# A change to a kernel

A Trainium2 kernel in Tile. Each change is traced through the code before it is run; then its result is given, and at the end why.

## The inputs

From the reference program:

~~~python
D_MODEL = 2048
BATCH = 1
SEQ = 1024
DEPTH = 1
DEC_BATCH = 8
DEC_SEQ = 16
PAST_LEN = 1024
CHUNK = 64
Q_BLOCK = 128
D_MIX = D_MODEL
D_POOL = D_MIX // 2
POOL_WINDOWS = (2, 4, 8, 16)
N_POOL_GROUPS = len(POOL_WINDOWS)
POOL_GROUP = D_POOL // N_POOL_GROUPS
POOL_HIST = max(POOL_WINDOWS) - 1
N_HEADS = 8
D_NOPE = 128
D_ROPE = 64
D_V = 128
D_MLA = N_HEADS * D_V
Q_RANK = D_MODEL // 4
KV_RANK = D_MODEL // 8
D_PLE = 256
ROPE_THETA = 10000.0
EPS = 1e-6
ATTN_SCALE = (D_NOPE + D_ROPE) ** -0.5
NEG_INF = -1e30
D_IN = 2 * D_POOL + Q_RANK + KV_RANK + D_ROPE + D_MLA
SPLIT_IDX = (D_POOL, 2 * D_POOL, 2 * D_POOL + Q_RANK, 2 * D_POOL + Q_RANK + KV_RANK,
             2 * D_POOL + Q_RANK + KV_RANK + D_ROPE)
kernel_name = 'hymba_pool_mla_streaming_step'
_drawn_inputs = setup_inputs
def setup_inputs(seed: int = 0) -> dict:
    key = jax.random.key(seed)
    ks = jax.random.split(key, 32)
    f32 = jnp.float32
    def nrm(k, shape, scale=1.0):
        return jax.random.normal(k, shape, f32) * scale
    def gain(k, n):
        return 1.0 + 0.1 * jax.random.normal(k, (DEPTH, n), f32)
    return {
        'x_prompt': nrm(ks[0], (BATCH, SEQ, D_MODEL)),
        'x_sample': nrm(ks[1], (DEC_BATCH, DEC_SEQ, D_MODEL)),
        'cache_ckv': nrm(ks[2], (DEPTH, DEC_BATCH, PAST_LEN, KV_RANK)),
        'cache_krope': nrm(ks[3], (DEPTH, DEC_BATCH, PAST_LEN, D_ROPE)),
        'state_pool': nrm(ks[4], (DEPTH, DEC_BATCH, POOL_HIST, D_POOL)),
        'p_prompt': nrm(ks[5], (DEPTH, BATCH, SEQ, D_PLE)),
        'p_sample': nrm(ks[6], (DEPTH, DEC_BATCH, DEC_SEQ, D_PLE)),
        'norm_g': gain(ks[7], D_MODEL),
        'w_in': nrm(ks[8], (DEPTH, D_MODEL, D_IN), D_MODEL ** -0.5),
        'q_norm_g': gain(ks[9], Q_RANK),
        'w_uq': nrm(ks[10], (DEPTH, Q_RANK, N_HEADS * (D_NOPE + D_ROPE)), Q_RANK ** -0.5),
        'kv_norm_g': gain(ks[11], KV_RANK),
        'w_ukv': nrm(ks[12], (DEPTH, KV_RANK, N_HEADS * (D_NOPE + D_V)), KV_RANK ** -0.5),
        'q_nope_g': gain(ks[13], D_NOPE),
        'q_rope_g': gain(ks[14], D_ROPE),
        'k_nope_g': gain(ks[15], D_NOPE),
        'k_rope_g': gain(ks[16], D_ROPE),
        'w_pool': nrm(ks[17], (DEPTH, N_POOL_GROUPS, POOL_GROUP, POOL_GROUP), POOL_GROUP ** -0.5),
        'pool_scale': gain(ks[18], D_POOL),
        'w_out': nrm(ks[19], (DEPTH, D_MIX, D_MODEL), D_MIX ** -0.5),
        'ple_norm_g': gain(ks[20], D_MODEL),
        'w_ple_gate': nrm(ks[21], (DEPTH, D_MODEL, D_MODEL), D_MODEL ** -0.5),
        'b_ple_gate': nrm(ks[22], (DEPTH, D_MODEL), 0.01),
        'w_ple': nrm(ks[23], (DEPTH, D_PLE, D_MODEL), D_PLE ** -0.5),
    }
def setup_inputs(seed=0):
    import zlib
    import numpy as np
    out = dict(_drawn_inputs(seed))
    spreads = {}
    factors = {'cache_ckv': 3.057,
     'cache_krope': 5.722,
     'q_norm_g': 8.0,
     'q_nope_g': 8.0,
     'q_rope_g': 8.0,
     'k_nope_g': 8.0,
     'ple_norm_g': 3.262,
     'b_ple_gate': 53.412}
    for name, (base, spread) in spreads.items():
        noise = np.random.default_rng([zlib.crc32(name.encode()), seed]).standard_normal(out[name].shape)
        drawn = base * np.exp(spread * noise) if base else spread * noise
        out[name] = __import__('jax').numpy.asarray(drawn.astype(out[name].dtype))
    for name, factor in factors.items():
        out[name] = (out[name] * factor).astype(out[name].dtype)
    return out
~~~

## The kernel

This version passes the check below. Parts that the changes do not touch are left out, as marked.

~~~python
from contextlib import ExitStack
import concourse.bass as bass
from concourse import mybir
F32 = mybir.dt.float32
F32R = mybir.dt.float32r
I32 = mybir.dt.int32
AF = mybir.ActivationFunctionType
ALU = mybir.AluOpType
AX = mybir.AxisListType
PSUM = bass.MemoryType.PSUM
DRAM = bass.MemoryType.DRAM
D = 2048
SEQ = 1024
NB = 8
NS = 16
NTOK = SEQ + NB * NS
P = 128
KT = D // P
TB = 384
NT = NTOK // TB
HIST = 15
H = 8
DN = 128
DR = 64
QR = 512
KVR = 256
EPS = 1e-6
SCALE = (DN + DR) ** -0.5
NEG = -1e30
RSQRT_SEED = 1597463007.0
WKC = 4
GAINS = (("norm_g", KT), ("ple_norm_g", KT), ("q_norm_g", 4), ("kv_norm_g", 2), ("b_ple_gate", KT), ("pool_scale", 8),
         ("q_nope_g", 1), ("k_nope_g", 1))
class K:
    def __init__(self, tc, io):
        self.tc, self.nc, self.io = tc, tc.nc, io
        self.n = 0
        self.queue = []
    def later(self, gen):
        if next(gen, self) is not self:
            self.queue.append(gen)
    def tick(self):
        self.queue = [g for g in self.queue if next(g, self) is not self]
    def name(self, s):
        self.n += 1
        return f"{s}_{self.n}"
    def t(self, pool, shape, tag, dt=F32, **kw):
        return pool.tile(shape, dt, tag=tag, name=self.name(tag), **kw)
    def split(self, hi, lo, src, scale=None, eng=None):
        nc = self.nc
        eng = eng or nc.vector
        if scale is None:
            nc.scalar.activation(hi, src, AF.Copy)
            eng.tensor_tensor(lo, src, hi, ALU.subtract)
        else:
            nc.scalar.activation(hi, src, AF.Copy, scale=scale)
            eng.scalar_tensor_tensor(lo, src, scale, hi, ALU.mult, ALU.subtract)
    def mm3(self, out, sh, sl, mh, ml, start, stop):
        mm = self.nc.tensor.matmul
        mm(out, sh, mh, start=start, stop=False)
        mm(out, sl, mh, start=False, stop=False)
        self.last = mm(out, sh, ml, start=False, stop=stop)
    def rsqrt(self, pool, y, v, tag):
        ve = self.nc.vector
        shape = list(y.shape)
        a = self.t(pool, shape, tag + "a")
        ve.tensor_scalar(y.bitcast(I32), v.bitcast(I32), -0.5, RSQRT_SEED, ALU.mult, ALU.add)
        for _ in range(3):
            ve.tensor_tensor(a[:], y, y, ALU.mult)
            ve.scalar_tensor_tensor(a[:], a[:], -0.5, v, ALU.mult, ALU.mult)
            ve.scalar_tensor_tensor(y, a[:], 1.5, y, ALU.add, ALU.mult)
    def spread(self, pool, ps, out, r):
        nc = self.nc
        n = r.shape[1]
        rb = self.t(pool, [P, n, P], "sq")
        nc.vector.tensor_copy(rb[:], r[:].unsqueeze(2).to_broadcast([P, n, P]))
        for j in range(n):
            nc.tensor.transpose(ps[:, j * P:(j + 1) * P], rb[:, j, :], self.ident[:])
        nc.scalar.activation(out[:], ps[:, :n * P], AF.Copy)
def load_w(k, wp, src, chunks=range(KT // WKC), scales=None, bufs=5):
    nc = k.nc
    out = {}
    for c in chunks:
        raw = k.t(wp, [P, WKC, P], "wraw", bufs=3)
        nc.sync.dma_start(raw[:], src[:, c * WKC:(c + 1) * WKC, :])
        hi = k.t(wp, [P, WKC, P], "wh", F32R, bufs=bufs)
        lo = k.t(wp, [P, WKC, P], "wl", F32R, bufs=bufs)
        if scales is None:
            k.split(hi[:], lo[:], raw[:])
        else:
            for j in range(WKC):
                kt = c * WKC + j
                k.split(hi[:, j, :], lo[:, j, :], raw[:, j, :], scales[:, kt:kt + 1])
        out[c] = (hi, lo)
    return out
def project(k, ps, w, xh, xl, kts=range(KT)):
    for i, kt in enumerate(kts):
        hi, lo = w[kt // WKC]
        j = kt % WKC
        k.mm3(ps, hi[:, j, :], lo[:, j, :], xh[:, i, :], xl[:, i, :], i == 0, i == len(kts) - 1)
def phase1(k, sc):
    tc, nc, io = k.tc, k.nc, k.io
    es, left = ExitStack(), ExitStack()
    ap = [left.enter_context(tc.tile_pool(name="p1a", bufs=1, reuse_waits="tile")),
          es.enter_context(tc.tile_pool(name="p1b", bufs=1, side="right", reuse_waits="tile"))]
    wp = es.enter_context(tc.tile_pool(name="p1w", bufs=1, side="right", reuse_waits="tile"))
    rp = es.enter_context(tc.tile_pool(name="p1r", bufs=1, side="right", reuse_waits="tile"))
    mp = es.enter_context(tc.tile_pool(name="p1m", bufs=1, space=PSUM, reuse_waits="tile"))
    xh, xl = zip(*[[k.t(ap[t > 0], [P, KT, TB], f"A{t}{x}", F32R) for x in "hl"] for t in range(NT)])
    R = [k.t(rp, [P, TB], f"R{t}") for t in range(NT)]
    def mm_bank():
        return k.t(mp, [P, 512], "mm", bufs=4)
    def aux_bank():
        return k.t(mp, [P, 512], "aux", bufs=2)
    cts = [("ckv", 20), ("ckv", 21), ("kr", 0)] + [("cq", 16 + i) for i in range(4)]
    cts += [("gp", 8 + i) for i in range(8)] + [("u", i) for i in range(8)]
    def weights(kind, ct):
        if kind != "kr":
            return load_w(k, wp, io["w_in"][ct])
        out = []
        for c in range(KT // WKC):
            raw = k.t(wp, [P, WKC, DR], "wraw", bufs=3)
            nc.sync.dma_start(raw[:], io["w_kr"][:, c * WKC:(c + 1) * WKC, :])
            hl = k.t(wp, [P, WKC, P], "wh", F32R, bufs=5)
            k.split(hl[:, :, :DR], hl[:, :, DR:], raw[:])
            out.append(hl)
        return out
    k.ones = k.t(k.cp, [P, P], "ones")
    nc.vector.memset(k.ones[:], 1.0)
    nc.scalar.activation(k.ones[:], k.ones[:], AF.Copy)
    w0 = {}
    with tc.tile_pool(name="p1x", bufs=1, side="right", reuse_waits="tile") as xp:
        for t in range(NT):
            for a, b in ([(0, 1), (1, 2)] if t == 0 else [(0, 2)]) + [(j, j + 2) for j in range(2, KT, 2)]:
                raw = k.t(xp, [P, 2, TB], "xraw", bufs=4)
                nc.sync.dma_start(raw[:, :b - a, :], io["xT"][t][:, a:b, :])
                if t == 0 and a % WKC == 0:
                    w0.update(load_w(k, wp, io["w_in"][cts[0][1]], [a // WKC]))
                if t == 0 and a == 0:
                    consts(k)
                for i in range(a, b):
                    k.split(xh[t][:, i, :], xl[t][:, i, :], raw[:, i - a, :], k.norm_g[:, i:i + 1])
    nc.sync.dma_start(k.ident[:], io["ident"])
    stats = [(k.t(rp, [P, 3, 4], f"part{t}"), k.t(rp, [P, 3], f"ssq{t}"), k.t(rp, [P, 3], f"inv{t}")) for t in range(NT)]
    def row_factor(xp, t, j):
        part, v, r = stats[t]
        for i in range(4):
            raw = k.t(xp, [P, D // 4], "xnat", bufs=3)
            nc.scalar.dma_start(raw[:], io["xN"][3 * t + j][:, i * D // 4:(i + 1) * D // 4])
            nc.scalar.activation(raw[:], raw[:], AF.Square, accum_out=part[:, j, i:i + 1])
        if j == 2:
            nc.vector.tensor_reduce(v[:], part[:], AX.X, ALU.add)
            nc.vector.tensor_scalar(v[:], v[:], 1.0 / D, EPS, ALU.mult, ALU.add)
            k.rsqrt(xp, r[:], v[:], "rs")
            yield
            yield
            yield
            k.spread(xp, aux_bank(), R[t], r)
    def latent_factor(lp, kind, t, acc):
        yield
        yield
        a = aux_bank()
        for j in range(3):
            nc.tensor.matmul(a[:, j:j + 1], acc[:, j * P:(j + 1) * P], k.ones[:, :1], start=True, stop=True)
        r = stats[t][2]
        v = k.t(lp, [P, 3], "lv")
        s = k.t(lp, [P, 3], "ls")
        nc.vector.tensor_tensor(v[:], r[:], r[:], ALU.mult)
        nc.vector.scalar_tensor_tensor(v[:], a[:, :3], 1.0 / (KVR if kind == "ckv" else QR), v[:], ALU.mult, ALU.mult)
        nc.vector.tensor_scalar_add(v[:], v[:], EPS)
        k.rsqrt(lp, s[:], v[:], "lrs")
        nc.vector.tensor_tensor(s[:], s[:], r[:], ALU.mult)
        yield
        yield
        out = k.t(lp, [P, TB], "srow")
        k.spread(lp, aux_bank(), out, s)
        nc.sync.dma_start(sc["s_" + kind][t][:], out[:])
    def gated(pool, kind, n, t, w):
        ps = mm_bank()
        project(k, ps[:, :TB], w, xh[t], xl[t])
        k.tick()
        ev = k.t(pool, [P, TB], "ev", bufs=3)
        nc.vector.tensor_tensor(ev[:], ps[:, :TB], R[t][:], ALU.mult)
        nc.scalar.activation(ev[:], ev[:], AF.Silu)
        nc.sync.dma_start(sc[kind][t][:, n, :], ev[:])
    with tc.tile_pool(name="p1c", bufs=1, side="right", reuse_waits="tile") as lp:
        kc = k.t(lp, [P, 9, DR], "kc")
        ks = k.t(lp, [P, 9, DR], "ks")
        rope_tables(k, lp, kc, ks, io["k_rope_g2"], 1.0)
        acc = {}
        for i, (kind, ct) in enumerate(cts[:7]):
            w, wn = (w0 if i == 0 else wn), weights(*cts[i + 1])
            for t in range(NT):
                ps = mm_bank()
                if kind == "kr":
                    for kt in range(KT):
                        st = w[kt // WKC][:, kt % WKC, :]
                        nc.tensor.matmul(ps[:, :TB], st, xh[t][:, kt, :], start=kt == 0, stop=False)
                        nc.tensor.matmul(ps[:, :TB], st, xl[t][:, kt, :], start=False, stop=kt == KT - 1)
                    k.tick()
                    k.later(rope_key(k, lp, aux_bank, ps, R[t], kc, ks, t, sc))
                    continue
                project(k, ps[:, :TB], w, xh[t], xl[t])
                k.tick()
                for j in range(6 * i + 2 * t, min(6 * i + 2 * t + 2, 9)):
                    k.later(row_factor(lp, *divmod(j, 3)))
                first = ct in (20, 16)
                last = ct in (21, 19)
                n = ct - (20 if kind == "ckv" else 16)
                ev = k.t(lp, [P, TB], "ev", bufs=3)
                nc.scalar.activation(ev[:], ps[:, :TB], AF.Copy)
                nc.sync.dma_start(sc[kind][t][:, n, :], ev[:])
                if first:
                    acc[t] = k.t(lp, [P, TB], f"acc{t}")
                    nc.vector.tensor_tensor(acc[t][:], ev[:], ev[:], ALU.mult)
                else:
                    sq = k.t(lp, [P, TB], "sq")
                    nc.vector.tensor_tensor(sq[:], ev[:], ev[:], ALU.mult)
                    nc.vector.tensor_tensor(acc[t][:], acc[t][:], sq[:], ALU.add)
                if last:
                    k.later(latent_factor(lp, kind, t, acc[t]))
        for i in range(2):
            w, wn = wn, weights(*cts[8 + i])
            for t in range(NT):
                gated(lp, "gp", i, t, w)
    with tc.tile_pool(name="p1p", bufs=1, side="right", reuse_waits="tile") as pp:
        inv = k.t(pp, [P, 16], "inv")
        nc.sync.dma_start(inv[:], io["inv_cnt"])
        pool = Pool(k, pp, aux_bank, inv, sc)
        late = None
        for i, (kind, ct) in enumerate(cts[9:]):
            w, wn = wn, weights(*(cts[10 + i] if 10 + i < len(cts) else ("gm", 22)))
            for t in range(NT):
                if kind == "gp":
                    gated(pp, kind, ct - 8, t, w)
                    continue
                ps = mm_bank()
# ... lines 238 to 243 left out
                pool.tile(ct, t, ps, R[t])
# ... lines 245 to 250 left out
    gp = es.enter_context(tc.tile_pool(name="p1g", bufs=1, side="right", reuse_waits="tile"))
    for i in range(1, 8):
        w, wn = wn, weights("gm", 23 + i) if i < 7 else None
        for t in range(NT):
            gated(gp, "gm", i, t, w)
            if i == 7 and t == 0:
                left.close()
                yield
    es.close()
    yield
def rope_tables(k, pool, tcos, tsin, gain2, scale):
    nc, io = k.nc, k.io
    g = k.t(pool, [P, 2, DR], "ropeg")
    nc.sync.dma_start(g[:], gain2.partition_broadcast(P))
    nc.sync.dma_start(tcos[:], io["rope_cos"])
    nc.sync.dma_start(tsin[:], io["rope_sin"])
    for tab, i in ((tcos, 0), (tsin, 1)):
        gb = g[:, i:i + 1, :].to_broadcast([P, 9, DR])
        nc.vector.scalar_tensor_tensor(tab[:], tab[:], float(scale), gb, ALU.mult, ALU.mult)
def rotate(k, out, xn, tmp, c, s, eng):
    h = DR // 2
    eng.tensor_tensor(tmp[..., :h], xn[..., h:], s[..., :h], ALU.mult)
    eng.tensor_tensor(tmp[..., h:], xn[..., :h], s[..., h:], ALU.mult)
    eng.tensor_tensor(xn, xn, c, ALU.mult)
    eng.tensor_tensor(out, xn, tmp, ALU.add)
def rope_key(k, lp, aux_bank, ps, R, kc, ks, t, sc):
    nc = k.nc
    x = k.t(lp, [P, TB], "ev", bufs=3)
    nc.vector.tensor_tensor(x[:], ps[:, :TB], R[:], ALU.mult)
    yield
    a = aux_bank()
    av = a[:, :TB].rearrange("p (j c) -> p j c", j=3)
# ... lines 283 to 300 left out
    nc.sync.dma_start(k.io["krope"][:, sl, :], o[:, :, 0, :])
    yield
    yield
    b = aux_bank()
    for j in range(3):
# ... lines 306 to 309 left out
class Pool:
    def __init__(self, k, pp, aux_bank, inv, sc):
        self.k, self.pp, self.aux, self.inv, self.sc = k, pp, aux_bank, inv, sc
        self.d = {}
        self.prev = None
    def weights(self, g):
        k, pp = self.k, self.pp
        raw = k.t(pp, [P, 2, 256], "pwraw")
        k.nc.sync.dma_start(raw[:], k.io["w_pool"][g])
        self.wh = k.t(pp, [P, 2, 256], "pwh", F32R)
        self.wl = k.t(pp, [P, 2, 256], "pwl", F32R)
        k.split(self.wh[:], self.wl[:], raw[:])
    def window(self, u, n, out, w, lead=()):
        k, pp, nc = self.k, self.pp, self.k.nc
        L = n + HIST
# ... lines 325 to 338 left out
        k, pp, nc, io, sc = self.k, self.pp, self.k.nc, self.k.io, self.sc
# ... lines 340 to 366 left out
        k, pp, nc, sc = self.k, self.pp, self.k.nc, self.sc
# ... lines 368 to 383 left out
def consts(k):
    nc, io, cp = k.nc, k.io, k.cp
    n = io["gains"].shape[1]
    g = k.t(cp, [P, n], "gains")
    nc.sync.dma_start(g[:], io["gains"])
    o = 0
    for nm, w in GAINS:
        setattr(k, nm, g[:, o:o + w])
        o += w
    k.ident = k.t(cp, [P, P], "ident")
class Embed:
    def __init__(self, k, es, sc, banks, bufs=2):
        self.k, self.sc, self.banks, self.bufs = k, sc, banks, bufs
        self.at = None
        self.pl = es.enter_context(k.tc.tile_pool(name="p5a", bufs=1, side="right", reuse_waits="tile"))
        self.pp = es.enter_context(k.tc.tile_pool(name="p5p", bufs=1, space=PSUM, reuse_waits="tile"))
# ... lines 400 to 421 left out
class Shared:
    def __init__(self, k):
        self.left = ExitStack()
        pl = self.left.enter_context(k.tc.tile_pool(name="mid", bufs=1, reuse_waits="tile"))
        self.wkh = k.t(pl, [P, 2, H * DN], "wkh", F32R)
        self.wkl = k.t(pl, [P, 2, H * DN], "wkl", F32R)
    def late(self, k, es):
        pr = es.enter_context(k.tc.tile_pool(name="midr", bufs=1, side="right", reuse_waits="tile"))
        NQ = H * NS
        self.qp = k.t(pr, [P, 2, NB, NQ], "qp")
        self.qr = k.t(pr, [P, NB, NQ], "qr")
        self.lnew = k.t(pr, [P, NB, NQ], "lnew")
        self.cnw = [k.t(pr, [P, KVR + 2], f"cnw{x}", F32R) for x in "hl"]
        for tl, v in zip(self.cnw, (1.0, 0.0)):
            k.nc.scalar.activation(tl[:, KVR:], k.ones[:, :2], AF.Copy, scale=v)
def phase2(k, sc, sh, fill):
    tc, nc, io = k.tc, k.nc, k.io
    NQ = H * NS
    es = ExitStack()
    pl = es.enter_context(tc.tile_pool(name="p2a", bufs=1, reuse_waits="tile"))
    def bank(tag):
        return k.t(pp, [P, 512], tag, bufs=5 if tag == "pb" else 2)
    def raw_w(shape, src):
        raw = k.t(pl, shape, "raw", bufs=2)
        nc.sync.dma_start(raw[:], src)
        return raw
    def latent(nm, j, n, g, sfx="", bufs=2):
        t, cols = blk(j)
        pool = pl if nm == "ckv" and not sfx else pq
        raw = k.t(pool, [P, n, P], "raw" + nm + sfx, bufs=bufs if nm == "ckv" else 1)
        s = k.t(pl, [P, P], "srow", bufs=2)
        nc.sync.dma_start(raw[:], sc[nm][t][:, :, cols])
        nc.sync.dma_start(s[:], sc["s_" + nm][t][:, cols])
        for i in range(n):
            nc.vector.scalar_tensor_tensor(raw[:, i, :], raw[:, i, :], g[:, i:i + 1], s[:], ALU.mult, ALU.mult)
        hi = k.t(pool, [P, n, P], nm + "h" + sfx, F32R, bufs=bufs)
        lo = k.t(pool, [P, n, P], nm + "l" + sfx, F32R, bufs=bufs)
        k.split(hi[:], lo[:], raw[:])
        if nm == "ckv":
            nc.sync.dma_start(io["ckvT"][t][:, :, cols], raw[:])
        return hi, lo, raw
    wk = (sh.wkh, sh.wkl)
    wv = (k.t(pl, [P, 2, H * DN], "wvh", F32R), k.t(pl, [P, 2, H * DN], "wvl", F32R))
    def load_kv(c):
        sl = slice((c % 2) * 512, (c % 2 + 1) * 512)
        w = (wk, wv)[c // 2]
        k.split(w[0][:, :, sl], w[1][:, :, sl], raw_w([P, 2, 512], io["w_kv"][:, :, c * 512:(c + 1) * 512])[:])
# ... lines 469 to 490 left out
    def halves(x, r):
        for c in range(2):
            hs = slice(4 * c, 4 * c + 4)
            nc.vector.tensor_tensor(x[:, hs, :], x[:, hs, :], r[:, hs, :], ALU.mult)
# ... lines 495 to 514 left out
    def keys_out(j, kn):
        kT = k.t(pw, [P, H, P], "T", bufs=2)
        for c in range(2):
            a = bank("pt")
            for i in range(4):
                nc.tensor.transpose(a[:, i * P:(i + 1) * P], kn[:, 4 * c + i, :], k.ident[:])
            nc.scalar.activation(kT[:, 4 * c:4 * c + 4, :], a[:].rearrange("p (h d) -> p h d", h=4), AF.Copy)
        nc.sync.dma_start(sc["kT"][:, :, j * P:(j + 1) * P].rearrange("h p q -> p h q"), kT[:])
    def queries(j):
        ch, cl, _ = cq[j]
        qn = k.t(pw, [P, H, DN + DR], "qn", bufs=2)
        for g in range(4):
            ps = bank("pb")
            for rt in range(4):
                k.mm3(ps[:, :TB], ch[:, rt, :], cl[:, rt, :], wq[g][0][:, rt, :], wq[g][1][:, rt, :], rt == 0, rt == 3)
            nc.scalar.activation(qn[:, 2 * g:2 * g + 2, :], ps[:, :TB].rearrange("p (h d) -> p h d", h=2), AF.Copy)
        r, rr = inv_norms(qn[:, :, :DN], qn[:, :, DN:])
        halves(qn[:, :, :DN], r)
        qr = k.t(pw, [P, H, DR], "qr", bufs=2)
        nc.vector.tensor_tensor(qr[:], qn[:, :, DN:], rr, ALU.mult)
        tmp = k.t(pw, [P, H, DR], "qtmp")
        rotate(k, qr[:], qr[:], tmp[:], qc[:, j:j + 1, :].to_broadcast([P, H, DR]),
               qs[:, j:j + 1, :].to_broadcast([P, H, DR]), nc.vector)
        return j, qn, qr
    def queries_out(j, qn):
        pos = slice(j * P, (j + 1) * P)
        qT = k.t(pw, [P, H, P], "T", bufs=2)
        for c in range(2):
            a = bank("pt")
            for i in range(4):
                nc.tensor.transpose(a[:, i * P:(i + 1) * P], qn[:, 4 * c + i, :DN], k.ident[:])
            nc.scalar.activation(qT[:, 4 * c:4 * c + 4, :], a[:].rearrange("p (h d) -> p h d", h=4), AF.Copy, scale=gqk[:])
        if j < 8:
            nc.sync.dma_start(sc["qT"][:, :, pos].rearrange("h p q -> p h q"), qT[:])
        return qT
    def rotary_out(j, qr):
        pos = slice(j * P, (j + 1) * P)
        rT = k.t(pw, [P, 4, P], "rT")
        a = bank("pt")
        for i in range(4):
            nc.tensor.transpose(a[:, i * P:(i + 1) * P], qr[:, 2 * i:2 * i + 2, :].rearrange("p h d -> p (h d)"), k.ident[:])
        nc.vector.tensor_copy(rT[:], a[:].rearrange("p (h d) -> p h d", h=4))
        nc.sync.dma_start(sc["qrT"][:, :, pos].rearrange("(a h) p q -> (h p) a q", h=2), rT[:])
    def hl(tag, shape, src):
        hi, lo = k.t(pw, shape, tag + "h", F32R), k.t(pw, shape, tag + "l", F32R)
        k.split(hi[:], lo[:], src)
        return hi, lo
    def latent_queries(g, q):
        w = hl("sw", [P, 4, KVR], raw_w([P, 4, KVR], io["w_kT"][:, 4 * g:4 * g + 4, :])[:])
        for rt in range(2):
            ps = k.t(pp, [P, 4, P], "pb", bufs=5)
            rs = slice(rt * P, (rt + 1) * P)
            for i in range(4):
                k.mm3(ps[:, i, :], w[0][:, i, rs], w[1][:, i, rs], q[0][:, i, :], q[1][:, i, :], True, True)
            for i in range(4):
                hs = slice((4 * g + i) * NS, (4 * g + i + 1) * NS)
                nc.vector.tensor_copy(sh.qp[:, rt, :, hs], ps[:, i, :].rearrange("p (b s) -> p b s", b=NB))
    def own_keys(c8):
        ch, cl, craw = c8
        mask = k.t(pw, [P, NB], "mask")
        nc.sync.dma_start(mask[:], io["own"])
        a = bank("pt")
        for rt in range(2):
            nc.tensor.transpose(a[:, rt * P:(rt + 1) * P], craw[:, rt, :], k.ident[:])
        k.split(sh.cnw[0][:, :KVR], sh.cnw[1][:, :KVR], a[:, :KVR])
        kraw = raw_w([P, P], sc["krT2"][NT - 1][:, TB - P:])
        kst = k.t(pw, [P, P], "kst", F32R)
        nc.scalar.activation(kst[:], kraw[:], AF.Copy)
        nc.vector.tensor_tensor(kst[DR:, :], kraw[DR:, :], kst[DR:, :], ALU.subtract)
        v = k.t(pw, [P, H], "v1", bufs=2)
        r = k.t(pw, [P, H], "r1", bufs=2)
        for c in range(2):
            ps = bank("pb")
            sl = slice(c * 512, (c + 1) * 512)
            for rt in range(2):
                k.mm3(ps[:], ch[:, rt, :], cl[:, rt, :], wk[0][:, rt, sl], wk[1][:, rt, sl], rt == 0, rt == 1)
            sq = k.t(pw, [P, 4, DN], "sq")
            nc.scalar.activation(sq[:], ps[:].rearrange("p (h d) -> p h d", h=4), AF.Square)
            nc.vector.tensor_reduce(v[:, 4 * c:4 * c + 4], sq[:], AX.X, ALU.add)
        nc.vector.tensor_scalar(v[:], v[:], 1.0 / DN, EPS, ALU.mult, ALU.add)
        k.rsqrt(pw, r[:], v[:], "rs")
        for c in range(2):
            bs = slice(4 * c, 4 * c + 4)
            q = hl("sw", [P, 2, 4, NQ], sh.qp[:, :, bs, :])
            qr = hl("sq", [P, 4 * NQ], sh.qr[:, bs, :].rearrange("p b q -> p (b q)"))
            ps, ro = bank("pb"), bank("pb")
            for rt in range(2):
                k.mm3(ps[:], ch[:, rt, :], cl[:, rt, :], *[x[:, rt, :, :].rearrange("p b q -> p (b q)") for x in q],
                      rt == 0, rt == 1)
            nc.tensor.matmul(ro[:], kst[:], qr[0][:], start=True, stop=False)
            nc.tensor.matmul(ro[:], kst[:], qr[1][:], start=False, stop=True)
            for i in range(4):
                nc.vector.tensor_tensor(sh.lnew[:, 4 * c + i, :].rearrange("p (h s) -> p h s", s=NS),
                                        ps[:, i * NQ:(i + 1) * NQ].rearrange("p (h s) -> p h s", s=NS),
                                        r[:].unsqueeze(2).to_broadcast([P, H, NS]), ALU.mult)
            lv = sh.lnew[:, bs, :].rearrange("p b q -> p (b q)")
            nc.vector.tensor_tensor(lv, lv, ro[:], ALU.add)
        nc.vector.tensor_tensor(sh.lnew[:], sh.lnew[:], mask[:].unsqueeze(2).to_broadcast([P, NB, NQ]), ALU.add)
    def rotary8():
        raw = k.t(pl, [P, H, P], "raw", bufs=2)
        for i in range(2):
            nc.sync.dma_start(raw[i * DR:(i + 1) * DR], sc["qrT"][:, :, SEQ:].rearrange("h p q -> p h q"))
        for h in range(H):
            nc.gpsimd.tensor_copy(sh.qr[:, :, h * NS:(h + 1) * NS], raw[:, h, :].rearrange("p (b s) -> p b s", b=NB))
    yield
    pp = es.enter_context(tc.tile_pool(name="p2p", bufs=1, space=PSUM, reuse_waits="tile"))
    pq = es.enter_context(tc.tile_pool(name="p2c", bufs=1, reuse_waits="tile"))
    pw = es.enter_context(tc.tile_pool(name="p2b", bufs=1, reuse_waits="tile"))
    cq = {8: latent("cq", 8, 4, k.q_norm_g)}
    wq = [(k.t(pq, [P, 4, TB], f"wqh{g}", F32R), k.t(pq, [P, 4, TB], f"wql{g}", F32R)) for g in range(4)]
    for g in range(4):
        for i in range(2):
            sl = slice(2 * i, 2 * i + 2)
            k.split(wq[g][0][:, sl, :], wq[g][1][:, sl, :], raw_w([P, 2, TB], io["w_uq"][g][:, sl, :])[:])
    ckv[8] = latent("ckv", 8, 2, k.kv_norm_g, "8", 1)
    qc = k.t(pq, [P, 9, DR], "qc")
    qs = k.t(pq, [P, 9, DR], "qs")
    rope_tables(k, pq, qc, qs, io["q_rope_g2"], SCALE)
    def key_steps(j):
        kp = keys(j)
        yield
        keys_out(*kp)
    def query_steps(j):
        _, qn, qr = queries(j)
        yield
        if j != 8:
            yield
        qT = queries_out(j, qn)
        if j == 8:
            q8.extend(hl(("sq", "q8")[g], [P, 4, P], qT[:, 4 * g:4 * g + 4, :]) for g in range(2))
        yield
        yield
        rotary_out(j, qr)
        if j == 8:
            rotary8()
    def run(gen):
        k.tick()
        k.later(gen)
    q8 = []
    k.later(key_steps(0))
    run(key_steps(1))
    run(query_steps(8))
    cq[0] = latent("cq", 0, 4, k.q_norm_g)
    run(query_steps(0))
    cq[1] = latent("cq", 1, 4, k.q_norm_g)
    run(query_steps(1))
    fill()
    latent_queries(0, q8[0])
    for j in range(2, 8):
        ckv[j], cq[j] = latent("ckv", j, 2, k.kv_norm_g), latent("cq", j, 4, k.q_norm_g)
        run(key_steps(j))
        if j == 2:
            latent_queries(1, q8[1])
        if j == 4:
            own_keys(ckv[8])
        run(query_steps(j))
    yield
    while k.queue:
        k.tick()
    es.close()
    yield
def out_units(k, pl, pp, wp, sc):
    nc, io = k.nc, k.io
    mix = [(k.t(pl, [P, 8, TB], f"M{t}h", F32R), k.t(pl, [P, 8, TB], f"M{t}l", F32R)) for t in range(NT)]
    def fill(t, cs):
        for c in cs:
            raw = k.t(pl, [P, TB], "mraw", bufs=6)
            nc.sync.dma_start(raw[:], sc["mixp"][t][:, c, :])
            k.split(mix[t][0][:, c, :], mix[t][1][:, c, :], raw[:], eng=(nc.gpsimd, nc.vector)[c % 2])
    def units():
        w = load_w(k, wp, io["w_out"][0], range(2), bufs=4)
        for ct in range(KT):
            wn = load_w(k, wp, io["w_out"][ct + 1], range(2), bufs=4) if ct + 1 < KT else None
            for t in range(NT):
                ps = k.t(pp, [P, 512], "f", bufs=1)
                project(k, ps[:, :TB], w, *mix[t], range(8))
                h = k.t(pl, [P, TB], "fev", bufs=2)
                nc.sync.dma_start(h[:], io["xT"][t][:, ct, :])
                nc.vector.tensor_tensor(h[:], ps[:, :TB], h[:], ALU.add)
                nc.sync.dma_start(sc["hp"][t][:, ct, :], h[:])
                yield
            w = wn
    return fill, units()
def attend_prompt(k, sc):
    tc, nc, io = k.tc, k.nc, k.io
    es, left = ExitStack(), ExitStack()
    pl = left.enter_context(tc.tile_pool(name="p3a", bufs=1, reuse_waits="tile"))
    HW = 512
    krh = k.t(pl, [P, SEQ], "krh", F32R)
    krl = k.t(pl, [P, SEQ], "krl", F32R)
    def rope_keys():
        for t in range(NT):
            n = min(TB, SEQ - t * TB)
            raw = k.t(pl, [P, HW], "raw", bufs=4)
            nc.sync.dma_start(raw[:, :n], sc["krT2"][t][:, :n])
            sl = slice(t * TB, t * TB + n)
            k.split(krh[:, sl], krl[:, sl], raw[:, :n], eng=nc.gpsimd)
    def load(h, f):
        cols = slice(f * HW, (f + 1) * HW)
        eng = nc.gpsimd
        def pair(tag, src, shape):
            raw = k.t(pl, shape, "raw", bufs=4)
            nc.sync.dma_start(raw[:], src)
            hi = k.t(pl, shape, tag + "h", F32R, bufs=3)
            lo = k.t(pl, shape, tag + "l", F32R, bufs=3)
            k.split(hi[:], lo[:], raw[:], eng=eng)
            return hi, lo
        q = pair("q", sc["qT"][h][:, cols], [P, HW])
        kk = pair("k", sc["kT"][h][:, cols], [P, HW])
        raw = k.t(pl, [P, HW], "raw", bufs=4)
        for i in range(2):
            nc.sync.dma_start(raw[i * DR:(i + 1) * DR, :], sc["qrT"][h][:, cols])
        st = k.t(pl, [P, HW], "stk", F32R, bufs=3)
        nc.scalar.activation(st[:], raw[:], AF.Copy)
        eng.tensor_tensor(st[DR:, :], raw[DR:, :], st[DR:, :], ALU.subtract)
        v = pair("v", sc["v"][h][:, f * 4:(f + 1) * 4, :], [P, 4, DN])
        return q, kk, st, v
    class Head:
        def __init__(self, h, first):
            self.h = h
            self.parts = [first]
            self.pts = {}
            self.gate = k.t(wl, [P, SEQ], "gate")
            self.out = k.t(wl, [P, SEQ], "out")
            for t in range(NT):
                n = min(TB, SEQ - t * TB)
                nc.sync.dma_start(self.gate[:, t * TB:t * TB + n], sc["gm"][t][:, h, :n])
        def scores(self, j):
            q = slice((j % 4) * P, (j % 4 + 1) * P)
            (qh, ql), _, st, _ = self.parts[j // 4]
            nk = (j + 1) * P
            s = k.t(pp, [P, 1024], "s", bufs=2)
            for a in range(0, nk, HW):
                b = min(nk, a + HW)
                kh, kl = self.parts[a // HW][1]
                w = slice(0, b - a)
                k.mm3(s[:, a:b], qh[:, q], ql[:, q], kh[:, w], kl[:, w], True, False)
                nc.tensor.matmul(s[:, a:b], st[:, q], krh[:, a:b], start=False, stop=False)
                nc.tensor.matmul(s[:, a:b], st[:, q], krl[:, a:b], start=False, stop=True)
            nc.vector.memset(s[:DR, nk - 64:nk], NEG)
            m = k.t(pl, [P, 1], "m", bufs=2)
            sm = k.t(pl, [P, 1], "sm", bufs=2)
            nc.vector.tensor_reduce(m[:], s[:, :nk], AX.X, ALU.max, negate=True)
            e = k.t(pl, [P, SEQ], "e", bufs=2)
            nc.scalar.activation(e[:, :nk], s[:, :nk], AF.Exp, bias=m[:], accum_out=sm[:])
            nc.vector.reciprocal(sm[:], sm[:])
            nc.vector.tensor_scalar_mul(e[:, :nk], e[:, :nk], sm[:])
            return e
        def turn(self, j, e):
            qq = slice((j % 2) * P, (j % 2 + 1) * P)
            for c in range(0, j + 1, 4):
                n = min(4, j + 1 - c)
                if (j // 2, c) not in self.pts:
                    self.pts[j // 2, c] = [k.t(wl, [P, 4, 256], f"pt{x}", F32R, bufs=3) for x in "hl"]
                pth, ptl = self.pts[j // 2, c]
                tp = k.t(pp, [P, 4, P], "t", bufs=2)
                for x in range(n):
                    nc.tensor.transpose(tp[:, x, :], e[:, (c + x) * P:(c + x + 1) * P], k.ident[:])
                nc.scalar.activation(pth[:, :n, qq], tp[:, :n, :], AF.Copy)
                nc.vector.tensor_tensor(ptl[:, :n, qq], tp[:, :n, :], pth[:, :n, qq], ALU.subtract)
        def values(self, i):
            o = k.t(pp, [P, 256], "o", bufs=1)
            last = 2 * i + 1
            for kt in range(last + 1):
                vh, vl = self.parts[kt // 4][3]
                pth, ptl = self.pts[i, kt // 4 * 4]
                qq = slice(P if kt == last else 0, 256)
                x = kt % 4
                k.mm3(o[:, qq], vh[:, x, :], vl[:, x, :], pth[:, x, qq], ptl[:, x, qq], kt == 0, kt == last)
            w = slice(i * 256, (i + 1) * 256)
            nc.vector.tensor_tensor(self.out[:, w], o[:], self.gate[:, w], ALU.mult)
            if i == 3:
                for t in range(NT):
                    n = min(TB, SEQ - t * TB)
                    nc.sync.dma_start(sc["mixm"][t][:, self.h, :n], self.out[:, t * TB:t * TB + n])
    part = load(0, 0)
    rope_keys()
    yield
    wp = es.enter_context(tc.tile_pool(name="w", bufs=1, side="right", reuse_waits="tile"))
    fs = ExitStack()
    fp = fs.enter_context(tc.tile_pool(name="p3f", bufs=1, side="right", reuse_waits="tile"))
    pp = fs.enter_context(tc.tile_pool(name="p3p", bufs=1, space=PSUM, reuse_waits="tile"))
    wl = left.enter_context(tc.tile_pool(name="p3b", bufs=1, reuse_waits="tile"))
    fill, units = out_units(k, fp, pp, wp, sc)
    late = None
    for h in range(H):
        hd = Head(h, part)
        for j in range(8):
            e = hd.scores(j)
            if h == 0 and j < 6:
                fill(j // 2, range(j % 2 * 4, j % 2 * 4 + 4))
            if late:
                late[0].values(late[1])
                late = None
            if j == 0:
                hd.parts.append(load(h, 1))
            if j == 4 and h + 1 < H:
                part = load(h + 1, 0)
            if j > (2 if h == 0 else 3 if h == H - 1 else 1):
                next(units, None)
            hd.turn(j, e)
            if j % 2:
                late = hd, j // 2
    late[0].values(late[1])
    left.close()
    yield wp
    for _ in units:
        pass
    fs.close()
    yield
    es.close()
    yield
def blk(j):
    t, o = divmod(j, TB // P)
    return t, slice(o * P, (o + 1) * P)
def attend_samples(k, sc, sh, between, fill):
    tc, nc, io = k.tc, k.nc, k.io
    es = ExitStack()
    bp = es.enter_context(tc.tile_pool(name="p4w", bufs=1, side="right", reuse_waits="tile"))
    kp = tc.tile_pool(name="p4k", bufs=1, reuse_waits="tile")
    kb = kp.__enter__()
    pp = es.enter_context(tc.tile_pool(name="p4p", bufs=1, space=PSUM, reuse_waits="tile"))
    NQ = H * NS
    NK = 9
    HK = 4
    KW = 448
    wkh, wkl, qp, qr, lnew, cnw = sh.wkh, sh.wkl, sh.qp, sh.qr, sh.lnew, sh.cnw
    def heads(a):
        return a.rearrange("p (h s) -> p h s", s=NS)
    def queries(b):
        m = m3[b % 2]
        k.split(m[0][:, :, P:], m[1][:, :, P:], qp[:, :, b, :])
        qhl = k.t(kb, [P, 2 * NQ], "qhl", F32R, bufs=2)
        k.split(qhl[:, :NQ], qhl[:, NQ:], qr[:, b, :])
        return m, qhl
    def keys(b, f):
        cols = slice(f * HK * P, (f + 1) * HK * P)
        raw = k.t(kb, [P, 2, HK * P], "raw", bufs=2)
        nc.sync.dma_start(raw[:], io["cache_T"][b][:, :, cols])
        ch = k.t(kb, [P, 2, HK * P], "ch", F32R, bufs=3)
        cl = k.t(kb, [P, 2, HK * P], "cl", F32R, bufs=3)
        k.split(ch[:], cl[:], raw[:], eng=nc.gpsimd if b + f else nc.vector)
        kraw = k.t(kb, [P, HK * P], "kraw", bufs=2)
        for i in range(2):
            nc.sync.dma_start(kraw[i * DR:(i + 1) * DR, :], io["cache_krT"][b][:, cols])
        ks = k.t(kb, [P, HK * P], "ks", F32R, bufs=2)
        nc.scalar.activation(ks[:], kraw[:], AF.Copy)
        nc.vector.tensor_tensor(ks[DR:, :], kraw[DR:, :], ks[DR:, :], ALU.subtract)
        return ch, cl, ks
    def scores(b, f, l, q, ch, cl, ks):
        m, qhl = q
        v = k.t(kb, [P, HK, H], "v", bufs=2)
        ls = k.t(bp, [P, HK, 3 * NQ], "ls", bufs=2)
        for j in range(HK):
            c = slice(j * P, (j + 1) * P)
            ps = k.t(pp, [P, 3, 512], "k", bufs=2)
            for g in range(3):
                n = KW if g < 2 else P + NQ
                for rt in range(2):
                    if g < 2:
                        mh, ml = wkh[:, rt, g * KW:(g + 1) * KW], wkl[:, rt, g * KW:(g + 1) * KW]
                    else:
                        mh, ml = m[0][:, rt, :], m[1][:, rt, :]
                    k.mm3(ps[:, g, :n], ch[:, rt, c], cl[:, rt, c], mh, ml, rt == 0, rt == 1)
            sh.last = nc.tensor.matmul(ps[:, 2, 2 * P:], ks[:, c], qhl[:], start=True, stop=True)
            sq = k.t(kb, [P, H * DN], "sq", bufs=2)
            nc.scalar.activation(sq[:, :2 * KW].rearrange("p (g c) -> p g c", g=2), ps[:, :2, :KW], AF.Square)
            nc.scalar.activation(sq[:, 2 * KW:], ps[:, 2, :P], AF.Square)
            nc.vector.tensor_reduce(v[:, j, :], sq[:].rearrange("p (h d) -> p h d", h=H), AX.X, ALU.add)
            nc.scalar.activation(ls[:, j, :], ps[:, 2, P:], AF.Copy)
        r = k.t(kb, [P, HK, H], "r", bufs=2)
        nc.vector.tensor_scalar(v[:], v[:], 1.0 / DN, EPS, ALU.mult, ALU.add)
        k.rsqrt(kb, r[:], v[:], "rs")
        for j in range(HK):
            nc.vector.tensor_tensor(heads(l[:, f * HK + j, :]), heads(ls[:, j, :NQ]),
                                    r[:, j, :].unsqueeze(2).to_broadcast([P, H, NS]), ALU.mult)
        lv = l[:, f * HK:(f + 1) * HK, :]
        eng = nc.vector if b == NB - 1 and f else nc.gpsimd
        eng.tensor_tensor(lv, lv, ls[:, :, NQ:2 * NQ], ALU.add)
        eng.tensor_tensor(lv, lv, ls[:, :, 2 * NQ:], ALU.add)
    def weigh(b, l):
        ns = []
        for f in range(2):
            raw = k.t(bp, [P, HK, KVR], "raw", bufs=2)
            nc.sync.dma_start(raw[:], io["cache_n"][b][:, f * HK:(f + 1) * HK, :])
            n = cn[(2 * b + f) % 3]
            k.split(n[0][:, :, :KVR], n[1][:, :, :KVR], raw[:], eng=nc.gpsimd)
            ns.append(n)
        mx = k.t(bp, [P, NQ], "mx")
        nc.vector.tensor_reduce(mx[:], l[:].rearrange("p k q -> p q k"), AX.X, ALU.max)
        a = k.t(pp, [P, P], "aux")
        nc.tensor.transpose(a[:], mx[:], k.ident[:])
        m = k.t(bp, [P, 1], "m")
        nc.vector.tensor_reduce(m[:], a[:], AX.X, ALU.max)
        mb = k.t(bp, [P, P], "mb")
        nc.vector.tensor_copy(mb[:], m[:].to_broadcast([P, P]))
        a = k.t(pp, [P, 1, P], "aux")
        nc.tensor.transpose(a[:, 0, :], mb[:], k.ident[:])
        eh = k.t(bp, [P, NK, NQ], "eh", F32R)
        el = k.t(bp, [P, NK, NQ], "el", F32R)
        for c in range(0, NK, 3):
            lc = l[:, c:c + 3, :]
            nc.vector.tensor_tensor(lc, lc, a[:].to_broadcast([P, 3, NQ]), ALU.subtract)
            nc.scalar.activation(lc, lc, AF.Exp)
            k.split(eh[:, c:c + 3, :], el[:, c:c + 3, :], lc)
        o = k.t(pp, [P, KVR + 2], "aux")
        for j in range(NK):
            mh, ml = [x[:, j % HK, :] for x in ns[j // HK]] if j < 8 else [x[:] for x in cnw]
            k.mm3(o[:], eh[:, j, :], el[:, j, :], mh, ml, j == 0, j == NK - 1)
# ... lines 924 to 953 left out
    kp.__exit__(None, None, None)
    yield
    weigh(*pend)
    with tc.issue_after(sh.last.ins):
        fill(lambda: k.t(pp, [P, 3, 512], "k", bufs=2)[:, 0, :])
    gate = k.t(bp, [P, H, P], "gate")
    nc.sync.dma_start(gate[:], sc["gm"][NT - 1][:, :, TB - P:])
    for g in range(4):
        raw = k.t(bp, [P, 2, 2 * DN], "raw", bufs=2)
# ... lines 963 to 966 left out
        ps = k.t(pp, [P, 3, 512], "k", bufs=2)[:, 0, :2 * P].rearrange("p (a q) -> p a q", a=2)
# ... lines 968 to 978 left out
    es.close()
    yield
def phase5(k, sc, wp):
    tc, nc, io = k.tc, k.nc, k.io
    es = ExitStack()
    ep = es.enter_context(tc.tile_pool(name="p6e", bufs=1, reuse_waits="tile"))
    ms = ExitStack()
    mp = ms.enter_context(tc.tile_pool(name="p6m", bufs=1, reuse_waits="tile"))
    def bank():
        return k.t(pp, [P, 512], "mm", bufs=7)
    def ev():
        return k.t(ep, [P, TB], "ev", bufs=5)
    def block(pool, t, tag, n):
        return k.t(pool, [P, n, TB], f"{tag}{t}h", F32R), k.t(pool, [P, n, TB], f"{tag}{t}l", F32R)
    def fill(b, c, src):
        raw = ev()
        nc.sync.dma_start(raw[:], src)
        k.split(b[0][:, c, :], b[1][:, c, :], raw[:])
    mix = [block(mp, t, "M", KT // 2) for t in range(NT)]
    for t in range(NT):
        for c in range(KT // 2):
            fill(mix[t], c, sc["mixm"][t][:, c, :])
    yield
    pp = es.enter_context(tc.tile_pool(name="p6p", bufs=1, space=PSUM, reuse_waits="tile"))
    ap = es.enter_context(tc.tile_pool(name="p6a", bufs=1, side="right", reuse_waits="tile"))
# ... lines 1004 to 1006 left out
    def w_out(ct):
        return load_w(k, wp, io["w_out"][ct], (2, 3), bufs=4)
    def w_gate(ct):
        return load_w(k, wp, io["w_ple_gate"][ct], scales=k.ple_norm_g, bufs=4)
    w = w_out(0)
    for ct in range(KT):
# ... lines 1013 to 1032 left out
    lp = es.enter_context(tc.tile_pool(name="p6l", bufs=1, reuse_waits="tile"))
    res.append(block(lp, NT - 1, "A", KT))
    for c in range(KT):
        fill(res[-1], c, sc["h"][:, c, :])
    R = acc
    for t in range(NT):
        a = k.t(pp, [P, 512], "aux")
        for j in range(3):
            nc.tensor.matmul(a[:, j:j + 1], acc[t][:, j * P:(j + 1) * P], k.ones[:, :1], start=True, stop=True)
        v = k.t(ep, [P, 3], "v", bufs=2)
        r = k.t(ep, [P, 3], "r", bufs=2)
# ... lines 1044 to 1062 left out
    es.close()
    yield
def scratch(dp, k):
    sc = {}
    for n, w in (("ckv", 2), ("cq", 4), ("gp", 8), ("gm", 8), ("mixp", 8), ("mixm", 8), ("hp", KT), ("ple", KT)):
        sc[n] = [k.t(dp, [P, w, TB], f"{n}{t}") for t in range(NT)]
    for n in ("s_ckv", "s_cq", "krT2"):
        sc[n] = [k.t(dp, [P, TB], f"{n}{t}") for t in range(NT)]
    sc["h"] = k.t(dp, [P, KT, TB], "h2")
    sc["kT"] = k.t(dp, [H, DN, SEQ], "kT")
    sc["v"] = k.t(dp, [H, P, 8, DN], "v")
    sc["qT"] = k.t(dp, [H, DN, SEQ], "qT")
    sc["qrT"] = k.t(dp, [H, DR, NTOK], "qrT")
    return sc
def layer(tc, io):
    k = K(tc, io)
    with tc.tile_pool(name="dram", bufs=1, space=DRAM) as dp, tc.tile_pool(name="const", bufs=1) as cp:
        sc = scratch(dp, k)
# ... lines 1081 to 1084 left out
        with ExitStack() as es:
# ... lines 1086 to 1093 left out
            def between(b):
                if b == 0:
                    embed.block(1, range(8, 16))
# ... lines 1097 to 1101 left out
            next(samples)
        wp = next(prompt)
        last = phase5(k, sc, wp)
        next(last)
        next(prompt)
        next(last)
        next(prompt)
def layouts(np, i):
# ... lines 1110 to 1119 left out
    def tiles(a):
        r, n = a.shape
        return c(a.reshape(r // P, P, n // P, P).transpose(2, 1, 0, 3))
    def cols(a):
        return c(a.reshape(-1, P).T)
# ... lines 1125 to 1142 left out
    pos = np.concatenate([np.arange(SEQ), np.tile(np.arange(1024, 1024 + NS), NB)]).astype(np.float32)
# ... lines 1144 to 1148 left out
    o["inv_cnt"] = np.tile(np.float32(1) / np.arange(1, 17, dtype=np.float32), (P, 1))
# ... lines 1150 to 1152 left out
_OUTS = {"yT": (KT, P, NT, TB), "ckvT": (NT, P, 2, TB), "krope": (P, 9, DR), "npool": (8, P, 9, HIST)}
def results(np, r):
    c = np.ascontiguousarray
    y = r["yT"].transpose(2, 3, 0, 1).reshape(NTOK, D)
    ckv = r["ckvT"].transpose(0, 3, 2, 1).reshape(NTOK, KVR)
    kr = r["krope"].transpose(1, 0, 2).reshape(NTOK, DR)
    pool = r["npool"].transpose(2, 3, 0, 1).reshape(9, HIST, 8 * P)
    return (c(y[:SEQ].reshape(1, SEQ, D)), c(y[SEQ:].reshape(NB, NS, D)),
            c(ckv[:SEQ].reshape(1, 1, SEQ, KVR)), c(kr[:SEQ].reshape(1, 1, SEQ, DR)), c(pool[:1].reshape(1, 1, HIST, 8 * P)),
            c(ckv[SEQ:].reshape(1, NB, NS, KVR)), c(kr[SEQ:].reshape(1, NB, NS, DR)),
            c(pool[1:].reshape(1, NB, HIST, 8 * P)))
def kernel(**inputs):
# ... lines 1165 to 1168 left out
    arrays = layouts(np, {n: np.asarray(a) for n, a in inputs.items()})
    nc = bacc.Bacc("TRN2", target_bir_lowering=False, num_devices=1)
    io = {n: nc.dram_tensor(n, a.shape, F32, kind="ExternalInput").ap() for n, a in arrays.items()}
    for n, s in _OUTS.items():
        io[n] = nc.dram_tensor(n, s, F32, kind="ExternalOutput").ap()
    with tile.TileContext(nc, schedule_with_timeline_sim=True) as tc:
        layer(tc, io)
    r = run_bass_kernel_spmd(nc, [arrays], core_ids=[0])
    return results(np, r.results[0])
~~~

## The check

Each version is built for the chip and then run in the instruction-level simulator with its race detector on. The run must end, and the outputs must be finite and agree with the reference within bounds. A version can fail by a data race, a semaphore race, a deadlock, NaN or inf, wrong values, a read of memory that it has not written, or a refusal by the build. The simulator fills memory that was never written with NaN and refuses most reads of bytes that still belong to an earlier tile. Tile gives a tile its slot at its first write; tiles of one tag take their slots in the order in which the code first writes them, while other ready work may be reordered; a deadlock over slots is found when the kernel is built.

## Change 1, to the kernel above

~~~diff
--- before.py
+++ after.py
@@ -681,12 +681,13 @@
             raw = k.t(pl, [P, TB], "mraw", bufs=6)
             nc.sync.dma_start(raw[:], sc["mixp"][t][:, c, :])
             k.split(mix[t][0][:, c, :], mix[t][1][:, c, :], raw[:], eng=(nc.gpsimd, nc.vector)[c % 2])
+    state = {"last": False}
     def units():
         w = load_w(k, wp, io["w_out"][0], range(2), bufs=4)
         for ct in range(KT):
             wn = load_w(k, wp, io["w_out"][ct + 1], range(2), bufs=4) if ct + 1 < KT else None
             for t in range(NT):
-                ps = k.t(pp, [P, 512], "f", bufs=1)
+                ps = k.t(pp, [P, 1024], "s", bufs=2) if state["last"] else k.t(pp, [P, 512], "f")
                 project(k, ps[:, :TB], w, *mix[t], range(8))
                 h = k.t(pl, [P, TB], "fev", bufs=2)
                 nc.sync.dma_start(h[:], io["xT"][t][:, ct, :])
@@ -694,7 +695,7 @@
                 nc.sync.dma_start(sc["hp"][t][:, ct, :], h[:])
                 yield
             w = wn
-    return fill, units()
+    return fill, units(), state
 def attend_prompt(k, sc):
     tc, nc, io = k.tc, k.nc, k.io
     es, left = ExitStack(), ExitStack()
@@ -795,7 +796,7 @@
     fp = fs.enter_context(tc.tile_pool(name="p3f", bufs=1, side="right", reuse_waits="tile"))
     pp = fs.enter_context(tc.tile_pool(name="p3p", bufs=1, space=PSUM, reuse_waits="tile"))
     wl = left.enter_context(tc.tile_pool(name="p3b", bufs=1, reuse_waits="tile"))
-    fill, units = out_units(k, fp, pp, wp, sc)
+    fill, units, state = out_units(k, fp, pp, wp, sc)
     late = None
     for h in range(H):
         hd = Head(h, part)
@@ -810,7 +811,7 @@
                 hd.parts.append(load(h, 1))
             if j == 4 and h + 1 < H:
                 part = load(h + 1, 0)
-            if j > (2 if h == 0 else 3 if h == H - 1 else 1):
+            if j > (1 if h == 0 else 4 if h >= H - 2 else 1):
                 next(units, None)
             hd.turn(j, e)
             if j % 2:
@@ -818,6 +819,7 @@
     late[0].values(late[1])
     left.close()
     yield wp
+    state["last"] = True
     for _ in units:
         pass
     fs.close()
~~~

### Trace

1. The hunks, in order.
 - `state = {"last": False}` is added in `out_units`, a Python dict.
 - In `units()` the PSUM tile `ps` becomes tag `"s"`, [P, 1024], bufs=2 if `state["last"]`, else tag `"f"`, [P, 512], with the pool's bufs.
 - `out_units` returns three values, and `attend_prompt` unpacks three.
 - The condition before `next(units, None)` becomes `j > (1 if h == 0 else 4 if h >= H - 2 else 1)`. This moves reads of `mix` and the writes to `hp`.
 - `state["last"] = True` is set after `yield wp`.

2. Does the PSUM pool still fit? In `p3p`, `"s"` is 1024 fp32 = 4096 bytes = 2 banks, times 2 = 4 banks. `"t"` is [P, 4, P] = 2048 bytes, 2 banks. `"o"` is padded to one bank. `"f"` without `bufs` takes `bufs=1` of `tile_pool(name="p3p", bufs=1, ...)`, one bank. The sum is 4 + 2 + 1 + 1 = 8 banks, the 8 per partition that the Trainium skill's PSUM page gives. It closes.

3. Is the `"s"` tile legal for a unit's output? `ps[:, :TB]` is 384 fp32 = 1536 bytes from the start of a two-bank slot, so each matmul stays in one 2 KiB bank. The first `mm3` has start=True at `i == 0`, which clears that bank's written-bits, and the last has stop=True at kt 7. The shape and tag equal those in `Head.scores`. Nothing stale is added.

4. Does the flag reach the generator in time, and is the pool open? `units` reads `state["last"]` at each trip, after resuming from its `yield`. The flag is set before `for _ in units`, and `fs.close()` follows the loop. `left.close()` ends `p3a` and `p3b`, while `mix`, `fev` and `mraw` live in `fp`, under `fs`. The earlier `"s"` tiles are last read by `memset`, `tensor_reduce` and `Exp` in `scores`, all traced before; Tile orders the slot's reuse. This is sound.

5. How many units run where? The total is 16 * 3 = 48. Head 0 runs j = 2..7, 6 units; heads 1 to 5 run 6 each, 30; heads 6 and 7 run j = 5..7, 3 each. That gives 42, so 6 remain for the tail loop (before: 5 + 36 + 4 = 45, 3 left). No unit is lost, and `hp` is still completed before `fs.close()`.

6. With head 0 starting at j = 2, is `mix` filled before each unit reads it? The writer is `fill(j // 2, range(j % 2 * 4, j % 2 * 4 + 4))` for j < 6, called before `next` in the same trip:
 - j=0: t=0, c 0..3
 - j=1: t=0, c 4..7
 - j=2: t=1, c 0..3
 - j=3: t=1, c 4..7
 - j=4: t=2, c 0..3
 - j=5: t=2, c 4..7

 The reader is `project(k, ps[:, :TB], w, *mix[t], range(8))`, where `kts` has eight entries and `xh[:, i, :]` runs over i = 0..7. The first `next` gives ct=0, t=0.
 - j=2: reads `mix[0]`, c 0..7. All written at j = 0 and 1.
 - j=3: reads `mix[1]`, c 0..7. Written at j = 2 and in this trip.
 - j=4: reads `mix[2]`, c 0..7. Only c 0..3 are written.

7. Could anything else supply `mix[2]` chunks 4..7? The tiles `M2h` and `M2l` are allocated once in `out_units`, and `fill` is the only printed writer. The writes for c 4..7 are traced at j=5, after the j=4 matmuls that read them. Tile derives dependencies from the access history, so those later writes become write-after-read against the matmuls and wait for them. No reordering can place them first. With the old threshold, t=0, 1, 2 ran at j = 3, 4, 5, and t=2 came just after its last chunks were filled. The new start is one trip too early.

8. What does the read meet? The slot belongs to `M2h`/`M2l` since the c=0 write, but the bytes of chunks 4..7 have no write by that tile. The space holds either an earlier pool's bytes or memory that nothing wrote. Both are invalid reads in the unit ct=0, t=2.

9. From head 0's j=5 on, the units (ct=1, t=0 and later) find all chunks written, since `fill` precedes `next` there. The late units in heads 6 and 7 only shift work.

10. Weighing: the PSUM borrow, the flag and the unit count hold. The early read of half of `mix[2]` is fixed by trace order and met on every schedule, early in head 0. The forecast is a refused read of unwritten or foreign bytes, ahead of any NaN or wrong value it would cause in `hp`.

Verdict before the run: it reads memory that it has not written, or goes out of bounds (chance of passing: 3 in 100).

### Result

The version read memory that it had not written, or went out of bounds.

~~~text
RuntimeError: Attempt to read data for sbuf tensor M2h_2114_12944 (id: 1673) accessed memory that's potentially conflicting with
  - wvh_2095_12867 (line 48, 
~~~

## Trying a fix

Steps 6 to 8 found this fault. `M2h` is the high half of `mix[2]`, whose chunks 4 to 7 are unwritten at head 0's j=4. The message finds `wvh`, a value weight tile of `attend_samples`, on those bytes; it is cut after "line 48,". A repair must let those fills precede the third unit.

~~~diff
--- before.py
+++ after.py
@@ -812,5 +812,5 @@
             if j == 4 and h + 1 < H:
                 part = load(h + 1, 0)
-            if j > (1 if h == 0 else 4 if h >= H - 2 else 1):
+            if j > (2 if h == 0 else 4 if h >= H - 2 else 1):
                 next(units, None)
             hd.turn(j, e)
~~~

Head 0's units now run at j = 3, 4 and 5 with `mix[0]`, `mix[1]` and `mix[2]` complete. The units number 5 + 30 + 6 = 41, so 7 remain for the tail, which keeps the borrowed `"s"` slots. PSUM stays at 8 banks. The remaining risk is the untested tail: a slot deadlock or a race there while `phase5` has begun filling. The flag, pool lifetimes and slot reuse all look sound, so a pass is likely. Chance of passing: 91 in 100.

The patched version passed the check.

The pass confirms the cause: with head 0's first unit back at j = 3, the read of `mix[2]` follows its last fill. The patch cures the fault; the patched version was not run on a chip. It gives up the change's earlier start in head 0. The later starts in heads 6 and 7, the flag and the tail's `"s"` slots stay, passed together and not proven singly.

## Why change 1 failed

The rule comes from the check's statement: most reads of bytes that still belong to an earlier tile are refused. Tile orders accesses to the same bytes as they are traced, so a write traced after a read of those bytes can only be held behind it. Before the change, head 0's condition was `j > 2`. The third unit then ran at j = 5, after `fill` in the same trip, and that alone protected the read.

A chip would be harmed too (not run): nothing orders a correct write before the matmul, so the sum stored in `hp` for ct = 0, t = 2 would use stale data. The code settles this.

The trace in hindsight. Step 6 decided it, by setting the `fill` schedule beside the unit schedule; steps 7 and 8 closed the ordering and the foreign bytes. Recounted: 42 units before the tail and 6 in it, against 45 and 3 in the kernel before the change and 41 and 7 in the patched version; 8 banks.

Step 4 is false in one place: the earlier `"s"` tiles are "last read by `memset`, `tensor_reduce` and `Exp`". `nc.vector.memset(s[:DR, nk - 64:nk], NEG)` writes; the readers are the `tensor_reduce` and the `Exp`, the latter last. Its conclusion is untouched.

The message settles the alternative left open in step 8 for the bytes it reports: they were an earlier tile's. The PSUM borrow and the flag stay in the patched version.

To carry over. When a change starts a consumer earlier, or fills its inputs later, in a loop that fills them piecemeal, list trip by trip which chunks are written and which the consumer reads, up to the last tile filled.
